# Two-layer stack: recurrent and pooling mixer, latent attention, squared-ReLU feed-forward

A Trainium2 kernel in Tile, and a series of changes to it. Each change is traced through the code, then its result is given.

The kernel runs two layers over 1,152 tokens in chunks of 288 or 384 columns, with a recurrent and pooling mixer in the first layer and latent attention in the second, each followed by a squared-ReLU feed-forward. Weights and activations are split into a high and a low F32R part by `split`, and `mm3` multiplies them with three matmuls into PSUM banks. Raw weights arrive by DMA, most of them in the three `raw` slots of `wp`, and their split pairs live in the three `hlh` and `hll` slots of `state["wl"]` or in own tiles such as `late` and `far`. In `out_proj` each round keeps four weight pairs and walks four chunks, adding every output block into `x` with `accum`. Tile generates the semaphores and the slot waits, while TensorE is under `tc.manual_schedule` and issues in code order.

## The inputs

The reference program's inputs, by name, type and shape:

~~~text
x_prompt: float32 [1, 128, 1024]
x_sample: float32 [1, 1024, 1024]
state_l0_lru: float32 [1, 2, 512]
cache_l1_ckv: float32 [1, 128, 256]
cache_l1_kpe: float32 [1, 128, 32]
c: float32 [1, 1024]
c_ctx: float32 [1024]
l0_w_mod: float32 [1024, 6144]
l0_b_mod: float32 [6144]
l0_g_mix: float32 [1024]
l0_g_ffn: float32 [1024]
l0_w_in: float32 [1024, 1536]
l0_conv_w: float32 [4, 512]
l0_conv_b: float32 [512]
l0_lru_w_a: float32 [2, 8, 64, 64]
l0_lru_b_a: float32 [2, 512]
l0_lru_w_i: float32 [2, 8, 64, 64]
l0_lru_b_i: float32 [2, 512]
l0_lru_lam: float32 [2, 512]
l0_pool_w: float32 [4, 128, 128]
l0_pool_scale: float32 [512]
l0_w_out: float32 [1024, 1024]
l0_ffn_w1: float32 [1024, 4096]
l0_ffn_w2: float32 [4096, 1024]
l1_w_mod: float32 [1024, 6144]
l1_b_mod: float32 [6144]
l1_g_mix: float32 [1024]
l1_g_ffn: float32 [1024]
l1_w_in: float32 [1024, 672]
l1_g_q: float32 [384]
l1_w_qb: float32 [384, 1536]
l1_g_kv: float32 [256]
l1_w_kvb: float32 [256, 2048]
l1_w_out: float32 [1024, 1024]
l1_ffn_w1: float32 [1024, 4096]
l1_ffn_w2: float32 [4096, 1024]
g_final: float32 [1024]
~~~

## The kernel

This version passes the check below. Parts that the changes do not touch are left out, as marked.

~~~python
import numpy as np
import concourse.bass as bass
import concourse.tile as tile
from concourse import mybir
from concourse.masks import make_identity
F32 = mybir.dt.float32
F32R = mybir.dt.float32r
AF = mybir.ActivationFunctionType
OP = mybir.AluOpType
AX = mybir.AxisListType
PSUM = bass.MemoryType.PSUM
DRAM = bass.MemoryType.DRAM
_E = mybir.EngineType
MANUAL = {_E.PE, _E.DVE}
P = 128
D = 1024
KT = D // P
NS = 1024
NP = 128
T = NS + NP
CH = 384
NC = T // CH
SPLIT = NS - 2 * CH
Q = 288
NQ = T // Q
QS = NS - (NQ - 1) * Q
GAP = 8
TL = T + GAP
POFF = NS + GAP
LCH = [(0, 384), (384, 384), (768, 392)]
PADW = TL + 16
NK = T + NP
DFF = 4096
EPS = 1e-6
HEADS = 16
QR = 384
KVR = 256
SCALE = 96.0 ** -0.5
WINDOWS = (2, 4, 8, 16)
V_BMOD = [0, 48]
V_GMIX = [96, 112]
V_GFFN = [104, 120]
V_GFIN = 128
V_CW = 136
V_CB = 152
V_BA = 156
V_BI = 164
V_LAM = 172
V_PS = 180
V_H0 = 184
V_GQ = 192
V_GKV = 195
V_N = 200
LATE = (("A11", 0), ("A12", 1), ("S3", 5), ("A22", 4), ("S2", 3), ("S1", 6), ("S4", 2))
PLAIN = (14, 15)
SLOW = {5} | {5 + 15 * r // 2 + d for r in range(16) for d in (5, 7)}
SB, TB, GB, OB = 3, 3, 1, 1
ORDER = {"pe": "Q0 Q1 Q2 T0 T1 T2 P F", "act": "Y X H0 H1 E0 E1 E2 H2", "ve": "Y X M0 M1 M2 B L0 L1 L2"}
def body(tc, A, O):
    with tc.manual_schedule(engines={mybir.EngineType.PE}):
        emit(tc, A, O)
def emit(tc, A, O):
# ... lines 63 to 67 left out
    def pool(name, bufs=1, side="left", space=None):
# ... lines 69 to 75 left out
        return tc.tile_pool(**kw)
    class Scope:
        def __init__(self, *a, **k):
            self.cm = pool(*a, **k)
            self.p = self.cm.__enter__()
            self.n = a[0]
            self.i = 0
        def t(self, shape, dt=F32, tag=None, bufs=None):
            self.i += 1
            nm = f"{self.n}_{tag or 't'}_{self.i}"
            kw = dict(name=nm)
            kw["tag"] = tag or nm
            if bufs is not None:
                kw["bufs"] = bufs
            return self.p.tile(list(shape), dt, **kw)
        def close(self):
            self.cm.__exit__(None, None, None)
    class Each:
        def __init__(self, name, side="left"):
            self.name, self.side, self.all = name, side, []
        def t(self, shape, dt=F32, tag=None, bufs=None):
            self.all.append(Scope(f"{self.name}{len(self.all)}", side=self.side))
            return self.all[-1].t(shape, dt, tag, bufs)
        def close(self):
            while self.all:
                self.all.pop().close()
# ... lines 102 to 107 left out
    def bank():
        return state["ps"].t([P, 512], tag="b", bufs=8)
# ... lines 110 to 126 left out
    sc_ffn = [cs.t([P, KT, 2]) for _ in range(2)]
    def split(hi, lo, src, eng=ve):
        if eng is None:
            po.tensor_scalar(hi, src, 1.0, 0.0, op0=OP.mult, op1=OP.add)
            eng = po
        else:
            act(hi, src, AF.Copy)
        eng.tensor_tensor(lo, src, hi.bitcast(F32), op=OP.subtract)
    def mm3(out, wh, wl, hh, hl, start, stop):
        mm(out, wh, hh, start=start, stop=False)
        mm(out, wh, hl, start=False, stop=False)
        mm(out, wl, hh, start=False, stop=stop)
    def load(src, cols=1024, scope=None, bufs=8):
        raw = (scope or wp).t([P, 1024], tag="at" if scope and bufs == 3 else "raw", bufs=bufs if scope else 3)
        nc.sync.dma_start(raw[:, :cols], src)
        return raw[:, :cols]
    def parts(raw, scope=None, tag="hl", bufs=3, eng=ve):
        s = scope or state["wl"]
        cols = raw.shape[-1]
        h = s.t([P, cols], F32R, tag=tag + "h", bufs=bufs)
        l = s.t([P, cols], F32R, tag=tag + "l", bufs=bufs)
        split(h, l, raw, eng=eng)
        return h, l
    def unit(src, cols=1024, scope=None, tag="hl", bufs=3, eng=ve):
        return parts(load(src, cols), scope, tag, bufs, eng)
    def mod_scale(l, which):
        o, g0, f0 = ((sc_mix, V_GMIX, 8), (sc_ffn, V_GFFN, 32))[which]
        g = vec[:, g0[l]:g0[l] + KT].unsqueeze(2).to_broadcast([P, KT, 2])
        ve.scalar_tensor_tensor(o[l], mod[l][:, f0:f0 + KT, :], 1.0, g, op0=OP.add, op1=OP.mult)
    def mod_steps(l, r, scope=None, bufs=8):
        pm = bank()
        ve.memset(pm, 0.0)
        for k in range(KT):
            raw = load(A[f"w_mod{l}"][k * P:(k + 1) * P, r * 1024:(r + 1) * 1024], scope=scope, bufs=bufs)
            for hf in range(2):
                g = 32 * (2 * (k % 2) + hf)
                mm(pm[g:g + 2, :], sil[:, k, :], raw[:, hf * 512:(hf + 1) * 512],
                   start=k < 2, stop=k >= KT - 2, tile_position=(0, g))
            yield
        row = (scope or wp).t([P, 512], tag="at" if scope and bufs == 3 else "raw", bufs=bufs if scope else 3)
        act(row, pm, AF.Copy)
        tp = bank()
# ... lines 169 to 178 left out
    def mod_slow(l, r, s, rs):
        acc = [s.t([P, CH], tag="acc", bufs=2) for _ in range(2)]
        for k in range(KT):
            if k % 3 == 0:
                raws = rs.t([P, 2, 2, Q], F32R, tag="at", bufs=3).rearrange("p a b q -> p (a b q)").bitcast(F32)
            raw = raws[:, k % 3 * CH:(k % 3 + 1) * CH]
            nc.sync.dma_start(raw, A[f"w_mod{l}"][k * P:(k + 1) * P, r * CH:(r + 1) * CH])
            for q in range(2):
                if k == 0:
                    ve.tensor_scalar(acc[q], raw, sil[:, k, q:q + 1], None, op0=OP.mult)
                else:
                    ve.scalar_tensor_tensor(acc[q], raw, sil[:, k, q:q + 1], acc[q], op0=OP.mult, op1=OP.add)
        pm = bank()
        ve.memset(pm, 0.0)
# ... lines 193 to 205 left out
    def run(*gens):
        for g in gens:
            for _ in g:
                pass
    def groups(c, ch=Q):
        cut = NS - c * ch
        return [(0, ch, 0)] if cut >= ch else [(0, cut, 0), (cut, ch, 1)]
    class Norm:
        def __init__(self, n, scope, ch=Q):
            self.n, self.s, self.ch = n, scope, ch
            self.acc, self.rs = {}, {}
        def square(self, c, x, eng=po, acc=None):
            if c not in self.acc:
                self.acc[c] = self.s.t([P, self.ch], tag="acc", bufs=2) if acc is None else acc
                act(self.acc[c], x, AF.Square)
            else:
                q = self.s.t([P, self.ch], tag="sq", bufs=2)
                act(q, x, AF.Square)
                eng.tensor_tensor(self.acc[c], self.acc[c], q, op=OP.add)
# ... lines 225 to 260 left out
    ahead = []
    def tick(us):
        for g in list(ahead):
            g[1] -= us
            if g[1] <= 0:
                g[1] = next(g[0], None)
                if g[1] is None:
                    ahead.remove(g)
    def begin(g):
        ahead.append([g, next(g)])
    class Tail:
        def __init__(self, norm, x, apply=None, eng=lambda c, m: po, wait=(2.5,) * NQ):
            self.norm, self.x, self.apply, self.due, self.eng, self.wait = norm, x, apply, [], eng, wait
        def after(self, c, m):
            self.norm.square(c, self.x[c][:, m, :], self.eng(c, m))
            if m == KT - 1:
                begin(self.norm.stat(c, self.ready, wait=self.wait[c]))
        def ready(self, c):
            if self.apply:
                self.apply(c)
            else:
                self.due.append(c)
    def accum(x, b, m, c, gate, gap=0):
        for a, e, g in groups(c):
            o = gap if g else 0
            xv = x[c][:, m, a:e]
            done = ve.scalar_tensor_tensor(xv, b[:, a + o:e + o], gate[:, m, g:g + 1], xv, op0=OP.mult, op1=OP.add)
        return done.ins if hasattr(done, "ins") else done
# ... lines 289 to 298 left out
    def chunk_pairs(s, n, ch=Q):
        return [(s.t([P, KT, ch], F32R), s.t([P, KT, ch], F32R)) for _ in range(n)]
# ... lines 301 to 316 left out
    def shifted(c):
        for k in range(KT):
            xv = xin[c][:, k, :]
            for a, b, g in groups(c, CH):
                sh = mod[0][:, k, g:g + 1]
                act(hs[c][0][:, k, a:b], xv[:, a:b], AF.Identity, bias=sh)
                ve.scalar_tensor_tensor(hs[c][1][:, k, a:b], xv[:, a:b], sh, hs[c][0][:, k, a:b].bitcast(F32),
                                        op0=OP.add, op1=OP.subtract)
    w0 = lambda m: unit(A["w_in0"][m])
    lam = vec[:, V_LAM:V_LAM + 8]
    kap = cs.t([P, 8])
# ... lines 328 to 377 left out
    def evac(dst, off, b, c, f):
        act(dst[:, off + c * CH:off + c * CH + (CH if c < 2 else SPLIT)], b[:, :(CH if c < 2 else SPLIT)], f)
        if c == 2:
            act(dst[:, off + POFF:off + POFF + NP], b[:, SPLIT:CH], f)
    def pads(t, p0):
        po.memset(t[:, 0:p0], 0.0)
        po.memset(t[:, p0 + NS:p0 + POFF], 0.0)
        po.memset(t[:, p0 + TL:PADW], 0.0)
# ... lines 386 to 390 left out
    def first_units(*cm):
        for c, m in cm:
            evac(xr[m], 2, project(u3[m], hs, c), c, AF.Copy)
# ... lines 394 to 413 left out
    def conv(m, xr):
        xc = cslot()[:, :TL]
        ve.tensor_scalar(xc, xr[:, 0:TL], vec[:, V_CW + m:V_CW + m + 1], vec[:, V_CB + m:V_CB + m + 1],
                         op0=OP.mult, op1=OP.add)
        for k in range(1, 4):
            ve.scalar_tensor_tensor(xc, xr[:, k:k + TL], vec[:, V_CW + 4 * k + m:V_CW + 4 * k + m + 1], xc,
                                    op0=OP.mult, op1=OP.add)
        return xc
    def gates(m, xc):
        xh = sl.t([P, TL], F32R, tag="xh", bufs=1)
        xl = sl.t([P, TL], F32R, tag="xl", bufs=1)
        split(xh, xl, xc)
        gh, gl = parts(load(A["w_gate"][m], 512), sl, "wg", 1)
        yield
        out = []
# ... lines 429 to 439 left out
    def lru(m, xc, z):
        R, I = [z[0], z[2]], [z[1], z[3]]
        S = [ring() for _ in range(2)]
        Q = [ring() for _ in range(2)]
# ... lines 444 to 466 left out
    def rnn_out(m, y):
        act(y[:, :TL], y[:, :TL], AF.Gelu_apprx_tanh)
        for a, e in ((0, NS), (POFF, TL)):
            ve.tensor_tensor(xr[m][:, a:e], xr[m][:, a:e], y[:, a:e], op=OP.mult)
    def windows(g, pb):
# ... lines 472 to 480 left out
        for off, j in ((0, 0), (POFF, 0), (NS - 8, 8), (TL - 8, 8)):
            e = cur[:, s0 + off:s0 + off + 8]
            po.tensor_tensor(e, e, edge[:, g, j:j + 8], op=OP.mult)
        d = tmp[i % 2][:, :TL]
        ve.scalar_tensor_tensor(d, cur[:, s0:s0 + TL], 1.0 / w, pb[:, 8:8 + TL], op0=OP.mult, op1=OP.subtract)
        dh = sl.t([P, TL], F32R, tag="xh", bufs=1)
        dl = sl.t([P, TL], F32R, tag="xl", bufs=1)
        split(dh, dl, d)
        pw = parts(load(A["w_pool"][:, g * P:(g + 1) * P], P), sl, "pw", 1)
        yield
        for o, n in LCH:
            b = bank()
            mm3(b[:, :n], pw[0], pw[1],
                dh[:, o:o + n], dl[:, o:o + n], True, True)
            act(pb[:, o:o + n], b[:, :n], AF.Copy, scale=vec[:, V_PS + g:V_PS + g + 1])
        nc.sync.dma_start(pd[g][:, :NS], pb[:, :NS])
        nc.sync.dma_start(pd[g][:, NS:], pb[:, POFF:TL])
        yield
    mods = iter([s for r in (2, 3, 4, 5) for s in [(r, i) for i in range(KT + 1)]])
    mgen = {}
    def mod_bg(n):
        for _ in range(n):
            s = next(mods, None)
            if s is not None:
                if s[0] not in mgen:
                    mgen[s[0]] = mod_steps(0, s[0])
                next(mgen[s[0]])
    pd = dr.t([4, P, T])
    xcs, gl_, wnd = {}, {}, {}
    def before_gates(m):
        gl_[m] = gates(m, xcs[m])
        next(gl_[m])
    def recurrence(m):
        z = next(gl_[m])
        if m in (1, 2):
            next(wnd[4 - m])
        lru(m, xcs[m], z)
        if m < 3:
            xcs[m + 1] = conv(m + 1, xr[m + 1])
    HOOKS = {(3, 0): [(recurrence, 0), (before_gates, 1)], (10, 0): [(recurrence, 1)],
             (4, 0): [(next, 3), (before_gates, 2)], (9, 0): [(recurrence, 2)],
             (5, 0): [(next, 2), (before_gates, 3)], (8, 0): [(recurrence, 3), (next, 1)],
             (6, 0): [(next, 1), (next, 0)], (7, 0): [(next, 0)]}
    def hook(w, c):
        mod_bg(1 + (c == 2))
        for f, i in HOOKS.get((w, c), ()):
            f(wnd[i] if f is next else i)
    xcs[0] = conv(0, xr[0])
    before_gates(0)
    first_units((2, 1), (2, 2))
    order = (3, 11, 10, 4, 9, 5, 8, 6, 7)
    for i, w in enumerate(order):
        if i + 1 < len(order):
            un = w0(order[i + 1])
        else:
            us0 = [unit(A["l0_w_out"][k * P:(k + 1) * P, :]) for k in (7, 6)]
        if w == 3:
            dst, off = xr.setdefault(w, gslot()), 2
        elif w > 7:
            dst, off = pslot(), 8
            wnd[w - 8] = windows(w - 8, dst)
        else:
            dst, off = (cslot if w == 5 else pslot)(), 0
        if off:
            pads(dst, off)
        else:
            po.memset(dst[:, NS:POFF], 0.0)
        for c in range(NC):
            evac(dst, off, project(u, hs, c), c, AF.Copy)
            hook(w, c)
        if 3 < w < 8:
            rnn_out(w - 4, dst)
        u = un
    ys = xr
    mod_bg(99)
    sl.close()
    sr.close()
    ht.close()
    sw = Each("wo", "right")
    pair = lambda: (sw.t([P, D], F32R), sw.t([P, D], F32R))
    far = [pair() for _ in range(3)]
    late = [pair()]
    xs_ = Each("x")
    x = [xs_.t([P, KT, Q]) for _ in range(NQ)]
    nsc = Scope("nt")
    nm = Norm(D, nsc)
    first = []
    def ffn_up(l, f, **kw):
        return [unit(A[f"ffn1_{l}"][2 * f + j], **kw) for j in range(2)]
    def out_proj(rounds, gate, scope, tail, between, ready={}):
        def parted_rows(ks, source, c):
            yt = {}
            for k in ks:
                if (k, c) in ready:
                    yt[k] = ready[k, c]
                    continue
                yh = scope.t([P, Q], F32R, tag="yh", bufs=6)
                yl = scope.t([P, Q], F32R, tag="yl", bufs=6)
                for a, e, src in source(k, c):
                    split(yh[:, a:e], yl[:, a:e], src, eng=(po, ve)[k % 2])
                yt[k] = (yh, yl)
            return yt
        for r, (ks, weights, source) in enumerate(rounds):
            early_rows = parted_rows(ks, source, 0) if r == 0 else None
            us = weights()
            for c in range(NQ):
                yt = early_rows if r == c == 0 else parted_rows(ks, source, c)
                between(r, c)
                for m in range(KT):
                    b = bank()
                    for j, k in enumerate(ks):
                        mm3(b[:, :Q], us[j][0][:, m * P:(m + 1) * P], us[j][1][:, m * P:(m + 1) * P],
                            *yt[k], j == 0, j == len(ks) - 1)
                    tick(1.5)
                    accum(x, b, m, c, gate)
                    if r == len(rounds) - 1:
                        tail.after(c, m)
    def into(t, src, eng=ve, scope=None):
        raw = load(src, scope=scope, bufs=2)
        split(t[0], t[1], raw, eng=eng)
        return t
    def right_sides(a):
        for o, p, q, op in ((2, 2, 3, OP.subtract), (3, 3, 0, OP.subtract), (0, 2, 0, OP.add), (1, 1, 0, OP.subtract)):
            po.tensor_tensor(a[:, :, o, :], a[:, :, p, :], a[:, :, q, :], op=op)
    def left_sides(quads, slots, low):
        sub = lambda o, p, q, op=OP.subtract: po.tensor_tensor(o, p, q, op=op)
        for name, _ in LATE:
            out = []
            for i, (a11, a12, a21, a22) in enumerate(quads):
                src = dict(A11=a11, A12=a12, A22=a22, S1=a11, S2=a22, S3=a21, S4=a12)[name]
                if name == "S3":
                    sub(a21, a11, a21)
                elif name == "S2":
                    sub(a22, a22, a21)
                elif name == "S1":
                    sub(a11, a22, a11, OP.add)
                elif name == "S4":
                    sub(a12, a12, a22)
                h, lo = next(slots)
                split(h, lo, src, eng=po if (name, i) in low else ve)
                out.append((h, lo))
            yield out
    def slots_of(pools):
        while True:
            for s in pools:
                h = s.t([P, 1024], F32R, tag="hlh", bufs=3 if s is state["wl"] else 2)
                lo = s.t([P, 1024], F32R, tag="hll", bufs=3 if s is state["wl"] else 2)
                for i in range(2):
                    yield h[:, i * 512:(i + 1) * 512], lo[:, i * 512:(i + 1) * 512]
    from_wp = lambda: wp.t([P, 1024], tag="raw", bufs=3)
    lone = lambda p: lambda: p.t([P, 1024], tag="raw", bufs=1)
    def down_quad(l, s, raws):
        r = [next(raws) for _ in range(2)]
        for j in range(2):
            nc.sync.dma_start(r[j], A[f"l{l}_ffn_w2"][(2 * s + j) * P:(2 * s + j + 1) * P, :])
        return r[0][:, :512], r[1][:, :512], r[0][:, 512:], r[1][:, 512:]
    def cycle(*makers):
        while True:
            for f in makers:
                yield f()
    DOWN_LOW = {(n, 1) for n, _ in LATE} | {("A12", 0), ("S4", 0)}
    def ffn(l, x, hs, hclose, tail, slow, then):
        fq = Scope(f"fq{l}", side="right")
        fw = Scope(f"fw{l}", side="right")
        fx = Scope(f"fx{l}", side="right")
        fu = Scope(f"fu{l}", side="right")
        gate = mod[l][:, 40:48, :]
        ns = DFF // 256
        four = lambda p, n=3: lambda: p.t([P, 2, 2, Q], F32R, tag="at", bufs=n)
        sg = slow(fu, fq)
        def up(s, c, w1):
            r = fu.t([P, 2, Q], tag="r", bufs=2)
            j, p = c % 2, 2 * (c % 2)
            for i in range(2):
                b = project(w1[i], hs, c)
                act(r[:, i ^ j, :], b[:, :Q], AF.Relu)
                if 8 * s + 2 * c + i in SLOW:
                    next(sg, None)
            n = 1 if j and s not in PLAIN else 2
            t = fu.t([P, 2, 2, Q], F32R, tag="ah", bufs=2)[:, :n]
            act(t[:, :, 0, :], r[:, :n, :], AF.Square)
            po.tensor_tensor(r, r, r, op=OP.mult)
            ve.tensor_tensor(t[:, :, 1, :], r[:, :n, :], t[:, :, 0, :].bitcast(F32), op=OP.subtract)
            nc.sync.dma_start(ad[s, c // 2][:, p:p + n], t.bitcast(F32))
            if s not in PLAIN:
                nc.sync.dma_start(ar[s, c // 2][:, p:p + 2], r)
        for s in range(ns):
            w1 = ffn_up(l, s) if s else [first.pop(0) for _ in range(2)]
            for c in range(NQ):
                up(s, c, w1)
        fu.close()
        hclose()
        def plain(slots, raws, ats):
            ws = []
            for s in PLAIN:
                q = down_quad(l, s, raws)
                for p, r in ((0, 2), (1, 3)):
                    w = []
                    for half in (q[p], q[r]):
                        h, lo = next(slots)
                        split(h, lo, half, eng=(po, ve)[len(w)])
                        w.append((h, lo))
                    ws.append(w)
            for c in range(NQ):
                ts = []
                p = 2 * (c % 2)
                for s in PLAIN:
                    t = next(ats)
                    nc.sync.dma_start(t.bitcast(F32), ad[s, c // 2][:, p:p + 2])
# ... lines 690 to 706 left out
        acc = {n: [ae.t([P, 4, Q]) for _ in range(2)] for n in ("A11", "S3", "A22", "S2", "S1", "S4", "A12")}
        def gated(c, half, src):
            for m in range(4):
                for a, e, q in groups(c):
                    act(src[:, m, a:e], src[:, m, a:e], AF.Copy, scale=gate[:, 4 * half + m, q:q + 1])
            xv = x[c][:, 4 * half:4 * half + 4, :]
            ve.tensor_tensor(xv, xv, src, op=OP.add)
        def collect(name, g):
            t = {n: a[g] for n, a in acc.items()}
            add = lambda e, o, p, q: e.tensor_tensor(t[o], t[p], t[q], op=OP.add)
            if name == "A12":
                add(ve, "A12", "A12", "A11")
            elif name == "S3":
                gated(2 * g, 0, t["A12"])
            elif name == "S2":
                add(ve, "S2", "S2", "A11")
                add(ve, "S3", "S3", "S2")
                add(ve, "A22", "A22", "S3")
            elif name == "S1":
                add(ve, "A11", "S3", "S1")
                add(ve, "S1", "S1", "S2")
                add(ve, "S4", "S4", "S1")
                gated(2 * g, 1, t["A22"])
            elif name == "S4":
                gated(2 * g + 1, 1, t["A11"])
                gated(2 * g + 1, 0, t["S4"])
        todo = [s for s in range(ns) if s not in PLAIN]
        for s in todo[::2]:
            end = s == todo[-2]
            cw = left_sides([down_quad(l, s + i, raws) for i in range(2)], slots, DOWN_LOW)
            right = []
            def direct(g, o):
                t = next(ats)
                nc.sync.dma_start(t.bitcast(F32), ad[s:s + 2, g, :, o, :, :].rearrange("s p h q -> p s h q"))
                return t
            begun = [direct(g, 0) for g in range(2)]
            for g in range(2):
                b = fb.t([P, 2, 4, Q], tag="b", bufs=2)
                nc.sync.dma_start(b, ar[s:s + 2, g].rearrange("s p o q -> p s o q"))
                right_sides(b)
                right.append(b)
            for name, o in LATE:
                ws = next(cw)
                for g in range(2):
                    if o > 2:
                        t = next(ats)
                        split(t[:, :, 0, :], t[:, :, 1, :], right[g][:, :, o - 3, :])
                    else:
                        t = begun[g] if o == 0 else direct(g, o)
                    for m in range(4):
                        b = bank()[:, :Q]
                        for j in range(2):
                            mm3(b, ws[j][0][:, m * P:(m + 1) * P], ws[j][1][:, m * P:(m + 1) * P],
                                t[:, j, 0, :], t[:, j, 1, :], j == 0, j == 1)
                        tick(0.8)
                        to = acc[name][g][:, m, :]
                        if s == todo[0]:
                            act(to, b, AF.Copy)
                        elif end and name == "S4":
                            accum(x, b, m, 2 * g + 1, gate)
                        else:
                            ve.tensor_tensor(to, b, to, op=OP.add)
                    if end:
                        collect(name, g)
        ae.close()
        fr.close()
        fb.close()
        fp = Scope(f"fp{l}", side="right")
        then()
        plain(slots_of([fw, state["wl"]]), raws, cycle(*[four(fq)] * 3, *[four(fp, 2)] * 2))
        for p in (fp, fz, fx, fw, fq):
            p.close()
    def enter_ffn(l, tail, hs):
        ap = lambda c: modulate(tail.norm, x, c, hs, l, True, spare=nsc)
        for c in tail.due:
            ap(c)
        tail.apply = ap
    ad = dr.t([DFF // 256, 2, P, 4, 2, Q])
    ar = dr.t([DFF // 256, 2, P, 4, Q])
    tail = Tail(nm, x, None, lambda c, m: ve, (5,) * 4)
    h0 = Each("ht0a")
    hs = chunk_pairs(h0, 2)
    bs = Scope("mix")
    def pooled(k, c):
        t = nsc.t([P, Q], tag=("xn", "sq")[k % 2], bufs=2)
        nc.sync.dma_start(t, pd[k - 4][:, c * Q:(c + 1) * Q])
        return [(0, Q, t)]
    def recurrent(k, c):
        return [(a, e, ys[k][:, c * Q + a + g * GAP:c * Q + e + g * GAP]) for a, e, g in groups(c)]
    wo = lambda k: A["l0_w_out"][k * P:(k + 1) * P, :]
    def load_x(r, c):
        if r == 0:
            for j in range(2):
                nc.sync.dma_start(x[c][:, 4 * j:4 * j + 4, :], A["x4"][c][:, 4 * j:4 * j + 4, :])
        elif c == 0:
            nc.sync.dma_start(O["lru"], lst)
        elif c == 1:
            first.extend(ffn_up(0, 0))
    out_proj([((7, 6, 5, 4), lambda: us0 + [into(late[0], wo(5), scope=bs), parts(load(wo(4), scope=bs, bufs=2))], pooled),
              ((0, 1, 2, 3), lambda: [into(far[j], wo(j)) for j in range(3)] + [unit(wo(3))], recurrent)],
             mod[0][:, 16:24, :], bs, tail, load_x)
    bs.close()
    sw.close()
    sg.close()
    ht = Each("ht1")
    hs += chunk_pairs(ht, 2)
    enter_ffn(0, tail, hs)
    xd = dr.t([NQ, P, KT, Q])
    od = dr.t([D, T])
    rld = dr.t([HEADS, T])
    hin = []
    def spill(c):
        modulate(nm, x, c, hin, 1, False, spare=nsc)
        nc.sync.dma_start(xd[c], x[c])
    def slow(sc, rs):
        for r in range(16):
            yield from mod_slow(1, r, sc, rs)
            if r in (5, 13):
                mod_scale(1, r // 13)
    hx = Each("hin")
    def leave():
        ht.close()
        h0.close()
    ffn(0, x, hs, leave, Tail(nm, x, spill, lambda c, m: (po, ve)[c // 3], (14, 12, 10, 6)), slow,
        lambda: hin.extend(chunk_pairs(hx, 4)))
    hs = hin
    kv = Scope("kv", side="right")
    cvh = kv.t([P, 2, NK], F32R)
    cvl = kv.t([P, 2, NK], F32R)
    ld = Scope("l1", side="right")
    cqr = ld.t([P, 3, T])
    kpr = ld.t([P, T])[64:128]
    cvr = ld.t([P, 2, NK])
    nc.sync.dma_start(cvr[:, :, NS:NS + NP], A["cckv"])
    split(cvh[:, :, NS:NS + NP], cvl[:, :, NS:NS + NP], cvr[:, :, NS:NS + NP])
    nkv = Norm(KVR, nsc)
    nq = Norm(QR, nsc)
    def kv_pieces(c):
        return [(a, e, T if g else c * Q) for a, e, g in groups(c)]
    def kv_apply(c):
        for a, e, o in kv_pieces(c):
            for k in range(2):
                v = cvr[:, k, o:o + e - a]
                ve.scalar_tensor_tensor(v, v, vec[:, V_GKV + k:V_GKV + k + 1], nkv.rs[c][:, a:e],
                                        op0=OP.mult, op1=OP.mult)
                split(cvh[:, k, o:o + e - a], cvl[:, k, o:o + e - a], v, eng=po)
    def q_scaled(c):
        for k in range(3):
            v = cqr[:, k, c * Q:(c + 1) * Q]
            ve.scalar_tensor_tensor(v, v, gq[:, k:k + 1], nq.rs[c], op0=OP.mult, op1=OP.mult)
    qacc = first_kv = first_q = None
    for m0 in (0, 3):
        us = [unit(A["w_in1"][m0 + j]) for j in range(3)]
        for c in range(NQ):
            cols = slice(c * Q, (c + 1) * Q)
            for j in range(3):
                b = project(us[j], hs, c)
                if m0 == 0 and j == 0:
                    act(kpr[:, cols], b[:64, :Q], AF.Copy)
                elif m0 == 0:
                    for a, e, o in kv_pieces(c):
                        act(cvr[:, j - 1, o:o + e - a], b[:, a:e], AF.Copy)
                    nkv.square(c, cvr[:, j - 1, c * Q:(c + 1) * Q] if c < NQ - 1 else b[:, :Q])
                else:
                    act(cqr[:, j, cols], b[:, :Q], AF.Copy)
                    if c == NQ - 1 and j == 0:
                        first_kv = load(A["w_kvb"][0])
                        first_q = load(A["w_qb"][0], 768)
                        qacc = wp.t([P, 1024], tag="raw", bufs=3)[:, :Q]
                    nq.square(c, b[:, :Q], ve if c == NQ - 1 else po, qacc)
            begin(nkv.stat(c, kv_apply) if m0 == 0 else nq.stat(c, q_scaled, inplace=c == NQ - 1))
    nc.sync.dma_start(O["ckv"], cvr[:, :, T:NK])
    nc.sync.dma_start(O["kpe"], kpr[:32, NS:T])
    hx.close()
    nsc.close()
    xs_.close()
    state["wl"].close()
    ab = Each("att")
    cqh = ab.t([P, 3, T], F32R)
    cql = ab.t([P, 3, T], F32R)
    wkv, wq, vraw, vt, qt = {}, {}, {}, {}, {}
    bw, bq, bv = Scope("wkv"), Scope("wq"), Scope("vr")
    def kv_weights(g, raw, eng):
        wkv[g] = parts(raw, bw, "wkv", 1, eng)
    def q_weights(g, raw, eng):
        wq[g] = parts(raw, bq, "wq", 1, eng)
    kv_weights(0, first_kv, ve)
    q_weights(0, first_q, ve)
    state["g"] = bank
# ... lines 896 to 908 left out
    def v_split(h):
        src = vraw[h // 4][:, :, (h % 4) * 64:(h % 4 + 1) * 64]
        vt[h] = aw.t([P, NK // P, P], F32R, tag="v", bufs=2)
        po.tensor_scalar(vt[h][:, :, 0:64], src, 1.0, 0.0, op0=OP.mult, op1=OP.add)
        po.tensor_tensor(vt[h][:, :, 64:128], src, vt[h][:, :, 0:64].bitcast(F32), op=OP.subtract)
    def k_proj(p2, c, eng=None):
        wh, wl = wkv[p2 // 2]
# ... lines 916 to 923 left out
        if eng is None:
            raw = aw.t([64, 2, 256], tag="qf", bufs=1)
            for i in range(2):
                act(raw[:, i, :], half[i], AF.Copy)
            half = [raw[:, i, :] for i in range(2)]
        for i in range(2):
            kh, kl = (t[0:64, o] for t in kt_[pr + i])
            split(kh, kl, half[i], eng=eng)
    def q_proj(h, c, eng=po):
        wh, wl = wq[h // 2]
# ... lines 934 to 942 left out
        ql = (aw or aq).t([P, CH], F32R, tag="ql", bufs=4 if aw else 1)
        split(qh, ql, qf, eng=eng)
        qt[h, c] = (qh, ql)
    SCH = [(0, CH, CH), (CH, CH, CH), (2 * CH, CH, CH)]
    class Block:
        def __init__(self, h, blk):
            self.h, self.blk = h, blk
            self.chunks = SCH if blk < 8 else [(NS, 256, P)]
            self.n = len(self.chunks)
            self.nks = (3, 3, 3) if blk < 8 else (1,)
            self.mx = aw.t([P, 4], tag="mx", bufs=4)
            self.sc, self.pt, self.tp = {}, {}, {}
# ... lines 955 to 962 left out
        def top(self, i):
            ve.tensor_reduce(self.mx[:, i:i + 1], self.sc[i][0], axis=AX.X, op=OP.max)
        def bias(self):
            self.nb = aw.t([P, 1], tag="nb", bufs=4)
            ve.tensor_reduce(self.nb, self.mx[:, 0:self.n], axis=AX.X, op=OP.max, negate=True)
        def exp(self, i):
            if i < self.n:
                v, w = self.sc[i]
                self.pt[i] = aw.t([P, CH], tag="p", bufs=5)
                act(self.pt[i][:, :w], v, AF.Exp, bias=self.nb,
                    accum_out=lsum[:, self.h, self.blk, i:i + 1])
        def transpose(self, g):
            nk = self.nks[g]
            b = sbank("t", TB)
            for i in range(nk):
                nc.tensor.transpose(b[:, i * P:(i + 1) * P], self.pt[g][:, i * P:(i + 1) * P], ident)
            self.tp[g] = b[:, :nk * P].rearrange("p (a q) -> p a q", a=nk)
        def high(self, g, hi, j):
            act(hi[g][:, :self.nks[g], j * P:(j + 1) * P], self.tp[g], AF.Copy)
        def rest(self, g, hi, lo, j):
            s_ = (slice(None), slice(0, self.nks[g]), slice(j * P, (j + 1) * P))
            ve.tensor_tensor(lo[g][s_], self.tp[g], hi[g][s_].bitcast(F32), op=OP.subtract)
# ... lines 985 to 987 left out
        def half(part):
            for k in range(nk):
                kt = k if nk > 1 else 9
                mm(b[:, :n], v[:, kt, :], part[k // 3][:, k % 3, :n],
                   start=part is hi and k == 0, stop=part is lo and k == nk - 1)
# ... lines 993 to 1015 left out
    kq = n2.t([P, NS])[64:128]
    ks = n2.t([P, NS])[64:128]
    ve.tensor_tensor(kq, kpr[:, :NS], tab[64:128, :NS], op=OP.mult)
    for r in (0, 32):
        act(ks[r:r + 32], kq[32 - r:64 - r], AF.Copy)
        nc.sync.dma_start(kp[r:r + 32, NS:NS + NP], A["ckpe"])
        ve.tensor_copy(kp[r:r + 32, T:NK], kpr[:32, NS:T])
    ve.tensor_tensor(kp[:, :NS], kq, ks, op=OP.add)
    split(kt_[0][0][64:128, :], kt_[0][1][64:128, :], kp)
    def rope_rows(j):
        for i in range(2):
            ve.tensor_copy(kt_[j][i][64:128, 0:1], kt_[0][i][64:128, 0:1].bitcast(F32))
            po.tensor_scalar(kt_[j][i][64:128, :], kt_[0][i][64:128, :].bitcast(F32), 1.0, 0.0, op0=OP.mult, op1=OP.add)
    def split_q(c):
        cols = slice(c * CH, (c + 1) * CH)
        for k in range(3):
            split(cqh[:, k, cols], cql[:, k, cols], cqr[:, k, cols], eng=(po, ve)[k % 2])
    split_q(0)
    split_q(1)
# ... lines 1035 to 1048 left out
    def sbank(tag, bufs):
        return pS.t([P, 512], tag=tag, bufs=bufs)
# ... lines 1051 to 1062 left out
    def plan():
# ... lines 1064 to 1068 left out
        for p2 in range(1, HEADS // 2):
            h = 2 * p2 - 2
            ks = ((h, 0), (h, 2), (h, 3), (h, 5), (h + 1, 0)) if p2 % 2 == 0 else (
                (h, 2), (h, 4), (h + 1, 1), (h + 1, 2), (h + 1, 5))
            for c, s in enumerate(ks):
                at[s] = (k_proj, p2, c)
            if p2 % 2 == 0:
                for t, s in enumerate(((h, 4), (h, 6), (h + 1, 1), (h + 1, 2), (h + 1, 6))):
                    at[s] = (v_proj, p2 // 2, t)
        return at
    def merge(ops, deps):
        seqs = [[t for t in o.split() if t in ops] for o in ORDER.values()]
        done = set()
        while any(seqs):
# ... lines 1083 to 1093 left out
    def normalised(k, c, f, rl, eng):
        cols = slice(c * Q, (c + 1) * Q)
        nc.sync.dma_start(f, od[k * P:(k + 1) * P, cols])
        for j in range(2):
            nc.sync.dma_start(rl[64 * j:64 * j + 64, :], rld[2 * k + j:2 * k + j + 1, cols].to_broadcast([64, Q]))
        eng.tensor_tensor(f, f, rl, op=OP.mult)
    first_heads = {}
    def prepare(k):
        f, rl = pre.t([P, Q], tag="f", bufs=1), pre.t([P, Q], F32R)
        yh = pre.t([P, Q], F32R)
        normalised(k, 0, f, rl.bitcast(F32), po)
        split(yh, rl, f, eng=po)
        first_heads[k, 0] = yh, rl
    def attention():
        nonlocal pre
# ... lines 1109 to 1122 left out
        for g in range(3):
            deps[f"k{g}"] = (f"j{g}",)
            deps[f"T{g}"] = (f"k{g}",)
            deps.update({f"H{g}": (f"T{g}",), f"L{g}": (f"H{g}",), f"M{g}": (f"Q{g}",), f"E{g}": ("B",)})
        for i, (h, blk) in enumerate(steps):
            if blk == 0 and h % 4 == 1 and h + 3 < HEADS:
                rk = load(A["w_kvb"][(h + 3) // 4])
            if blk == 0 and h % 2 == 0 and h + 2 < HEADS:
                rq = load(A["w_qb"][(h + 2) // 2], 768)
            nxt = Block(*steps[i + 1]) if i + 1 < len(steps) else None
            if blk == 8 or blk % 2 == 0:
# ... lines 1134 to 1226 left out
    of = Scope("of", side="right")
    bs = Scope("mix1", side="right")
    sw = Each("wo1", "right")
    far = [pair() for _ in range(3)]
    wo = lambda k: A["l1_w_out"][k * P:(k + 1) * P, :]
    def heads(k, c):
        f = of.t([P, Q], tag="of", bufs=3)
        rl = of.t([P, Q], tag="rl", bufs=3)
        normalised(k, c, f, rl, ve)
        return [(0, Q, f)]
    def load_x(r, c):
        if r == 0:
            nc.sync.dma_start(x[c], xd[c])
            if c == 0:
                run(last_sums)
        elif c == 1:
            first.extend(ffn_up(1, 0))
    out_proj([((0, 1, 2, 3), lambda: [into(early, wo(0), None)] + [unit(wo(k), eng=None) for k in (1, 2, 3)], heads),
              ((4, 5, 6, 7), lambda: [into(far[j], wo(4 + j)) for j in range(3)] + [unit(wo(7))], heads)],
             mod[1][:, 16:24, :], bs, tail, load_x, first_heads)
    sw.close()
    bs.close()
    of.close()
    pre.close()
# ... lines 1251 to 1254 left out
    def gain(c):
        for k in range(KT):
            xv = x[c][:, k, :]
            act(xv, xv, AF.Copy, scale=vec[:, V_GFIN + k:V_GFIN + k + 1])
    def finish(c):
        for k in range(KT):
            xv = x[c][:, k, :]
            (po if c == NQ - 2 or c == NQ - 1 and k in (0, 3) else ve).tensor_tensor(xv, xv, nm.rs[c], op=OP.mult)
            if k % 2:
                nc.sync.dma_start(O["y"][c][:, k - 1:k + 1, :], x[c][:, k - 1:k + 1, :])
    def done(c):
        gain(c)
        finish(c)
    class Last(Tail):
        def after(self, c, m):
            if c < NQ - 1:
                return super().after(c, m)
            xv = self.x[c][:, m, :]
            if m == 0:
                self.acc = nsc.t([P, Q], tag="acc", bufs=2)
                act(self.acc, xv, AF.Square)
                return
            q = nsc.t([P, Q], tag="sq", bufs=2)
            act(q, xv, AF.Square)
            if m < KT - 1:
                ve.tensor_tensor(self.acc, self.acc, q, op=OP.add)
                return
            gain(c)
            b = bank()[:, :Q]
            mm(b, ones, self.acc, start=True, stop=False)
            mm(b, ones, q, start=False, stop=True)
            nm.rs[c] = nsc.t([P, Q], tag="rs", bufs=2)
            act(nm.rs[c], b, AF.Sqrt, bias=epst, scale=1.0 / D)
            ve.reciprocal(nm.rs[c], nm.rs[c])
            finish(c)
# ... lines 1290 to 1300 left out
def _cols(v):
    return np.asarray(v).reshape(-1, P).T
def _units(w):
    k, m = w.shape
    return np.ascontiguousarray(w.reshape(k // P, P, m // P, P).transpose(2, 1, 0, 3).reshape(m // P, P, -1))
def layout(i):
    f = np.float32
    i = {k: np.asarray(v) for k, v in i.items()}
    A = {}
# ... lines 1310 to 1315 left out
    def put(o, a):
        a = _cols(a)
        v[:, o:o + a.shape[1]] = a
# ... lines 1319 to 1337 left out
    e = np.ones((4, 16), f)
    for g, w in enumerate(WINDOWS):
        left, right = w // 2, w - 1 - w // 2
        for t in range(8):
# ... lines 1342 to 1346 left out
    for m in range(4):
        for d in range(2):
            for g, nm in enumerate(("l0_lru_w_a", "l0_lru_w_i")):
                for b in range(2):
                    wg[m, 64 * b:64 * b + 64, 2 * d + g, 64 * b:64 * b + 64] = i[nm][d, 2 * m + b]
# ... lines 1352 to 1359 left out
    nope, pe = wq[..., :64], wq[..., 64:]
    parts = []
    for h in range(HEADS):
        parts.append(np.concatenate([nope[:, h], pe[:, h], pe[:, h][:, swap]], 1))
    wq = np.stack(parts, 1).reshape(3, P, HEADS // 2, 256)
    A["w_qb"] = np.ascontiguousarray(wq.transpose(2, 1, 0, 3).reshape(HEADS // 2, P, 768))
    wk = i["l1_w_kvb"].reshape(2, P, 4, 4, 2, 64)
# ... lines 1367 to 1381 left out
OUTS = {"y": (NQ, P, KT, Q), "lru": (P, 8), "ckv": (P, 2, NP), "kpe": (32, NP)}
def unlayout(r):
    y = np.asarray(r["y"]).transpose(2, 1, 0, 3).reshape(D, T).T
    lru = np.asarray(r["lru"]).T.reshape(1, 2, 512)
    ckv = np.asarray(r["ckv"]).transpose(2, 1, 0).reshape(1, NP, KVR)
    kpe = np.asarray(r["kpe"]).T[None]
    c = np.ascontiguousarray
    return c(y[None, NS:]), c(y[None, :NS]), c(lru), c(ckv), c(kpe)
def kernel(**inputs):
# ... lines 1391 to 1394 left out
    A = {k: nc.dram_tensor("in_" + k, v.shape, mybir.dt.from_np(v.dtype), kind="ExternalInput").ap()
         for k, v in arrays.items()}
    O = {k: nc.dram_tensor("out_" + k, s, F32, kind="ExternalOutput").ap() for k, s in OUTS.items()}
# ... lines 1398 to 1402 left out
~~~

## The check

Each version is built for the chip and then run in the instruction-level simulator with its race detector on. The run must end, and the outputs must be finite and agree with the reference within bounds. A version can fail by a data race (a PSUM bank conflict among them), a semaphore race, a deadlock, NaN or inf, wrong values, a read of memory that it has not written, or a refusal by the build. The simulator fills memory that was never written with NaN and refuses most reads of bytes that still belong to an earlier tile. Tile gives a tile its slot at its first write; tiles of one tag take their slots in the order in which the code first writes them, while other ready work may be reordered; a deadlock over slots is found when the kernel is built.

## Change 1, to the kernel above

~~~diff
--- before.py
+++ after.py
@@ -595,8 +595,8 @@
                     accum(x, b, m, c, gate)
                     if r == len(rounds) - 1:
                         tail.after(c, m)
-    def into(t, src, eng=ve, scope=None):
-        raw = load(src, scope=scope, bufs=2)
+    def into(t, src, eng=ve):
+        raw = load(src)
         split(t[0], t[1], raw, eng=eng)
         return t
     def right_sides(a):
@@ -802,7 +802,7 @@
             nc.sync.dma_start(O["lru"], lst)
         elif c == 1:
             first.extend(ffn_up(0, 0))
-    out_proj([((7, 6, 5, 4), lambda: us0 + [into(late[0], wo(5), scope=bs), parts(load(wo(4), scope=bs, bufs=2))], pooled),
+    out_proj([((7, 6, 5, 4), lambda: us0 + [into(late[0], wo(5)), unit(wo(4))], pooled),
               ((0, 1, 2, 3), lambda: [into(far[j], wo(j)) for j in range(3)] + [unit(wo(3))], recurrent)],
              mod[0][:, 16:24, :], bs, tail, load_x)
     bs.close()
~~~

The change drops the `scope` parameter of `into` and stages `wo(5)` and `wo(4)` of the first output projection in the `raw` tag of `wp` instead of in `bs`. Two things are to be checked: whether every `raw` slot of `wp` is read by its `split` before a later `load` needs it, and whether the remaining calls of `into` still bind their arguments as meant.

Without a scope, `load(src)` takes a `wp` tile with `tag="raw"` and three slots. In `into` and `unit` its only readers are the two instructions of `split`. For `wo(5)` these write `late[0]`, which has its own memory. For `wo(4)` they write an `hl` pair; that tag has three slots, `us0` holds two, and the third belonged to the last `u`, read by `project(u, hs, c)` earlier in TensorE's order.

So both raw tiles are released without any matmul of round 0. The raw tiles before them, of `us0` and `mod_bg`, wait only for work ahead of round 0. In round 1 `wo(0)` to `wo(2)` go to `far`. Of these four, only `wo(3)` waits for round 0 to free a pair, holding one raw slot; the two units of `ffn_up(0, 0)` take the other two raw slots and the other two freed pairs.

In `into(t, src, eng=ve)` the third place is still `eng`. `into(early, wo(0), None)` therefore passes `eng=None` and selects the `po` branch of `split`. The calls with `late[0]` and `far[j]` pass two arguments, and no printed call names `scope`.

Verdict: it passes the check.

Result: the version passed the check.

## Change 2, to the kernel above

~~~diff
--- before.py
+++ after.py
@@ -802,7 +802,7 @@
             nc.sync.dma_start(O["lru"], lst)
         elif c == 1:
             first.extend(ffn_up(0, 0))
-    out_proj([((7, 6, 5, 4), lambda: us0 + [into(late[0], wo(5), scope=bs), parts(load(wo(4), scope=bs, bufs=2))], pooled),
+    out_proj([((7, 6, 5, 4), lambda: us0 + [into(late[0], wo(5)), unit(wo(4))], pooled),
               ((0, 1, 2, 3), lambda: [into(far[j], wo(j)) for j in range(3)] + [unit(wo(3))], recurrent)],
              mod[0][:, 16:24, :], bs, tail, load_x)
     bs.close()
~~~

The change stages `wo(5)` and `wo(4)` of the first output projection through `wp` rather than through `bs`, and leaves the definition of `into` alone. Two things are to be checked: whether the three `raw` slots of `wp` turn over among these loads and those around them, and whether `us0` and the pair from `unit(wo(4))` fit together in the `hlh` and `hll` slots.

With no scope, `into` calls `load(src, scope=None, bufs=2)`. There `(scope or wp)` is `wp`, the tag is `"raw"`, and `bufs if scope else 3` gives three, so the 2 is ignored. Each raw tile of these rows is read only by `split`, and the raw tiles before them, of `us0` and `mod_bg`, wait only for work ahead of round 0. The split of `wo(5)` writes `late[0]` and waits for no slot; the split of `wo(4)` waits for one `hl` slot. In round 1 three raw tiles go into `far` the same way, `wo(3)` holds one until round 0 is done, and `ffn_up(0, 0)` takes two. Three slots serve this without a circle.

`us0` holds the pairs of rows 7 and 6, and `unit(wo(4))` is the third, in the slot of the last `u`, whose `project(u, hs, c)` calls come earlier on TensorE. Row 5 sits in `late[0]`. All four pairs exist before the first `mm3` group reads them, with `hlh` and `hll` at three of three. When round 0 ends, its three slots go to `wo(3)` and the two units of `ffn_up(0, 0)`.

Verdict: it passes the check.

Result: the version passed the check.

## Change 3, on top of change 1

~~~diff
--- before.py
+++ after.py
@@ -568,23 +568,19 @@
     def ffn_up(l, f, **kw):
         return [unit(A[f"ffn1_{l}"][2 * f + j], **kw) for j in range(2)]
     def out_proj(rounds, gate, scope, tail, between, ready={}):
-        def parted_rows(ks, source, c):
+        for r, (ks, weights, source) in enumerate(rounds):
+            us = weights()
             yt = {}
-            for k in ks:
-                if (k, c) in ready:
-                    yt[k] = ready[k, c]
-                    continue
-                yh = scope.t([P, Q], F32R, tag="yh", bufs=6)
-                yl = scope.t([P, Q], F32R, tag="yl", bufs=6)
-                for a, e, src in source(k, c):
-                    split(yh[:, a:e], yl[:, a:e], src, eng=(po, ve)[k % 2])
-                yt[k] = (yh, yl)
-            return yt
-        for r, (ks, weights, source) in enumerate(rounds):
-            early_rows = parted_rows(ks, source, 0) if r == 0 else None
-            us = weights()
             for c in range(NQ):
-                yt = early_rows if r == c == 0 else parted_rows(ks, source, c)
+                for k in ks:
+                    if (k, c) in ready:
+                        yt[k] = ready[k, c]
+                        continue
+                    yh = scope.t([P, Q], F32R, tag="yh", bufs=8)
+                    yl = scope.t([P, Q], F32R, tag="yl", bufs=8)
+                    for a, e, src in source(k, c):
+                        split(yh[:, a:e], yl[:, a:e], src, eng=(po, ve)[k % 2])
+                    yt[k] = (yh, yl)
                 between(r, c)
                 for m in range(KT):
                     b = bank()
@@ -802,7 +798,7 @@
             nc.sync.dma_start(O["lru"], lst)
         elif c == 1:
             first.extend(ffn_up(0, 0))
-    out_proj([((7, 6, 5, 4), lambda: us0 + [into(late[0], wo(5)), unit(wo(4))], pooled),
+    out_proj([((7, 6, 5, 4), lambda: us0 + [parts(load(wo(k), scope=bs, bufs=2)) for k in (5, 4)], pooled),
               ((0, 1, 2, 3), lambda: [into(far[j], wo(j)) for j in range(3)] + [unit(wo(3))], recurrent)],
              mod[0][:, 16:24, :], bs, tail, load_x)
     bs.close()
~~~

The change inlines `parted_rows` after `weights()`, gives `yh` and `yl` eight slots each, and builds the `wo(5)` pair with `parts` instead of in `late[0]`. Two things are to be checked: whether the enlarged `yh` and `yl` tags fit in SBUF in both calls of `out_proj`, and whether the `hlh` and `hll` slots can hold every weight pair that the first round keeps live.

A `yh` or `yl` tile is 288 float32, 1,152 B per partition, so sixteen take 18,432 B, which is 4,608 B more than twelve in each call. `mix` also gets two `raw` tiles of 4,096 B. Beside its 26,624 B the first call has `x` and `h0` at 36,864 B each, `wo` at 32,768, `hl` at 24,576 and `wp` at 12,288: 169,984 B, without the `ys`, `nt` and constant tiles, of the roughly 208 KiB that the Trainium skill's SBUF page calls usable. Size is not what stops this build.

`parts` with its defaults draws on `state["wl"]`, tag `hl`, three slots. `us0` holds two, for rows 7 and 6. The pair of `wo(5)` takes the third, left by the last `u`. The pair of `wo(4)` needs a fourth.

TensorE issues in code order. At `c` = 0, `m` = 0 it reaches `j` = 3, which reads `us[3]`, the pair of `wo(4)`, and stops. The three holders are read again at `m` = 1 and up to the last chunk, all behind that point, so none is released. `wo(4)` waits for a slot that only matmuls after its own can free: a deadlock.

Verdict: it deadlocks.

Result: the version deadlocked.

~~~text
DeadlockException: Deadlock detected!
Tile wl_hlh_31_2403 (needed by I-2405, InstActivation from kernel.py::133) is waiting for a slot of tag 'hlh' of pool 'wl' (bufs=3); all of that tag's slots are held by wl_hlh_25_2188, wl_hlh_27_2194, wl_hlh_29_2397.
Tile nt_sq_13_2823 (needed by I-2824, InstDMACopy from kernel.py::788) is waiting for a slot of tag 'sq' of pool 'nt' (bufs=2); all of that tag's slots are held by nt_sq_11_2697, nt_sq_9_2685.
Tile nt_xn_14_2829 (needed by I-2830, InstDMACopy from kernel.py::788) is waiting for a slot of tag 'xn' of pool 'nt' (bufs=2); all of that tag's slots are held by nt_xn_10_2691, nt_xn_12_2703.
[cut]
~~~

## Change 4, on top of change 2

~~~diff
--- before.py
+++ after.py
@@ -802,7 +802,7 @@
             nc.sync.dma_start(O["lru"], lst)
         elif c == 1:
             first.extend(ffn_up(0, 0))
-    out_proj([((7, 6, 5, 4), lambda: us0 + [into(late[0], wo(5)), unit(wo(4))], pooled),
+    out_proj([((7, 6, 5, 4), lambda: us0 + [parts(load(wo(k), scope=bs, bufs=2)) for k in (5, 4)], pooled),
               ((0, 1, 2, 3), lambda: [into(far[j], wo(j)) for j in range(3)] + [unit(wo(3))], recurrent)],
              mod[0][:, 16:24, :], bs, tail, load_x)
     bs.close()
~~~

The change builds both the `wo(5)` and `wo(4)` pairs with `parts`, from raw tiles staged in `bs`, and no longer fills `late[0]`. Two things are to be checked: whether the `hlh` and `hll` tags have a slot for each pair that the first round's matmuls read until its last chunk, and whether the two `raw` slots in `bs` fit in SBUF beside `yh` and `yl`.

`parts` called with its defaults allocates from `state["wl"]`, tags `hlh` and `hll`, with `bufs=3`. `us0` already holds two slots, for rows 7 and 6. The third was the last `u`'s, free once its `project(u, hs, c)` calls are done, and the pair of `wo(5)` takes it. The pair of `wo(4)` is the fourth.

Every `mm3` group of round 0 runs `j` over all four pairs. TensorE issues in code order, so at `c` = 0, `m` = 0 it stops at `j` = 3, which reads the pair of `wo(4)`. The pairs of 7, 6 and 5 are read again at `m` = 1 and on to chunk 3, all behind that matmul, so no slot is released. `wo(4)` waits for the matmuls and the matmuls wait for `wo(4)`. Behind it, chunk 0 holds four of the six `yh` slots, chunk 1 two, and its third row waits.

Twelve `yh` and `yl` tiles of 1,152 B and two `raw` tiles of 4,096 B make 22,016 B, exactly what `bs` holds in the kernel above, so space is no obstacle. The slots alone deadlock the build.

Verdict: it deadlocks.

Result: the version deadlocked.

~~~text
DeadlockException: Deadlock detected!
Tile wl_hlh_31_2427 (needed by I-2429, InstActivation from kernel.py::133) is waiting for a slot of tag 'hlh' of pool 'wl' (bufs=3); all of that tag's slots are held by wl_hlh_25_2188, wl_hlh_27_2194, wl_hlh_29_2421.
Tile nt_sq_11_2697 (needed by I-2698, InstDMACopy from kernel.py::792) is waiting for a slot of tag 'sq' of pool 'nt' (bufs=2); all of that tag's slots are held by nt_sq_7_2559, nt_sq_9_2685.
Tile mix_yh_15_2557 (needed by I-2561, InstActivation from kernel.py::133) is waiting for a slot of tag 'yh' of pool 'mix' (bufs=6); all of that tag's slots are held by mix_yh_11_2545, mix_yh_13_2551, mix_yh_1_2395, mix_yh_3_2401, mix_yh_5_2407, mix_yh_7_2413.
[cut]
~~~
